# A change to a kernel

A Trainium2 kernel in raw Bass. Each change is traced through the code before it is run; then its result is given, and at the end why.

## The inputs

From the reference program:

~~~python
D_MODEL = 1024
BATCH = 1
SEQ = 256
DEPTH = 2
PLE_DIM = 256
D_FF = 2752
M_HEADS = 4
M_HEAD_DIM = 256
M_WIDTH = M_HEADS * M_HEAD_DIM
M_CHUNK = 64
CONV_K = 4
A_Q_HEADS = 16
A_KV_HEADS = 4
A_HEAD_DIM = 64
A_GROUP = A_Q_HEADS // A_KV_HEADS
A_WIDTH = A_Q_HEADS * A_HEAD_DIM
A_KV_WIDTH = A_KV_HEADS * A_HEAD_DIM
WINDOW = 128
A_BLOCK = 128
EPS = 1e-6
N_IN = 4 * M_WIDTH + 2 * M_HEADS + A_WIDTH + 2 * A_KV_WIDTH + 2 * D_MODEL
D_MIX = D_MODEL
A_DIM = D_MIX // 4
A_GROUPS = 4
A_CHUNK = 128
B_HEAD_DIM = 128
B_DIM = D_MIX // 2
B_HEADS = B_DIM // B_HEAD_DIM
B_CONV = 4
B_CHUNK = 64
C_HEAD_DIM = 64
C_DIM = D_MIX - A_DIM - B_DIM
C_HEADS = C_DIM // C_HEAD_DIM
C_CONFIGS = ((128, 1), (512, 4), (2048, 16))
C_QBLOCK = 128
ROPE_THETA = 10000.0
IN_SIZES = (A_DIM, A_DIM, 3 * B_DIM, B_DIM, B_HEADS, B_HEADS, C_DIM, C_DIM, C_DIM)
D_IN = sum(IN_SIZES)
D_FF_2 = ((8 * D_MODEL // 3 + 127) // 128) * 128
N_EXPERTS = 8
TOP_K = 2
N_DENSE = (DEPTH + 1) // 2
def setup_inputs(seed=0):
    out = dict(first_inputs(seed))
    for name, value in second_inputs(seed + 1).items():
        if name != "x":
            out[name + "_2"] = value
    return out
def setup_inputs(seed=0):
    import zlib
    import numpy as np
    out = dict(_drawn_inputs(seed))
    spreads = {}
    factors = {'ffn1_norm': 2.697,
     'm_conv_b': 8.0,
     'm_igate_b': 46.714,
     'm_out_norm': 3.387,
     'a_q_norm': 8.0,
     'a_k_norm': 6.312,
     'a_sinks': 31.293,
     'ple_norm': 4.234,
     'a_ln_g_2': 26.464,
     'a_ln_b_2': 25.271,
     'a_bs_2': 22.019,
     'b_norm_g_2': 7.558}
    for name, (base, spread) in spreads.items():
        noise = np.random.default_rng([zlib.crc32(name.encode()), seed]).standard_normal(out[name].shape)
        drawn = base * np.exp(spread * noise) if base else spread * noise
        out[name] = __import__('jax').numpy.asarray(drawn.astype(out[name].dtype))
    for name, factor in factors.items():
        out[name] = (out[name] * factor).astype(out[name].dtype)
    return out
~~~

## The kernel

This version passes the check below. Parts that the changes do not touch are left out, as marked.

~~~python
from contextlib import ExitStack, contextmanager
import numpy as np
import concourse.bass as bass
from concourse import mybir
F32 = mybir.dt.float32
F32R = mybir.dt.float32r
U32 = mybir.dt.uint32
ALU = mybir.AluOpType
ACT = mybir.ActivationFunctionType
AX = mybir.AxisListType
P = 128
T = 256
# ... lines 13 to 23 left out
CHUNKS = 11
# ... lines 25 to 30 left out
def ffn_stream(parts):
    chunks = [(g, u, d, at, c) for g, u, d, at in parts for c in range(CHUNKS)]
    out = []
    for k in range(len(chunks) + 2):
        if k < len(chunks):
            g, u, _, at, c = chunks[k]
            out += [((g, u), at, "gu", (c, 0)), ((g, u), at, "gu", (c, 1))]
        if k >= 2:
            _, _, d, at, c = chunks[k - 2]
# ... lines 40 to 71 left out
STEPS = EXPERTS * CHUNKS
TURN, GATHER, SCATTER = 2, 5, 3
def expert_slabs():
    out = []
    for k in range(STEPS + 2):
        if k < STEPS:
            out += [(k // CHUNKS, 3 * (k % CHUNKS)), (k // CHUNKS, 3 * (k % CHUNKS) + 1)]
        if k >= 2:
            out.append(((k - 2) // CHUNKS, 3 * ((k - 2) % CHUNKS) + 2))
# ... lines 81 to 147 left out
class Count:
# ... lines 149 to 152 left out
    def get(self, key):
        return self.n.get(key, 0)
    def add(self, key, k=1):
        self.n[key] = self.get(key) + k
# ... lines 157 to 165 left out
    def own(self, name):
        return self.at(name, self.get(("made", name)))
    def slab(self):
        return self.add("slab") - 1
    def due(self, m):
        out = []
        while self.get("conv") <= min(m, self.slabs - 1):
            out.append(self.add("conv") - 1)
        return out
    def align(self):
        for who in ("act_unit", "dve_unit"):
# ... lines 177 to 183 stand in the diff
gate_abs gate_ln rows_ready as_full as_max as_exp as_p aT_full aT_out av_full ha_out ha_hi ha_split tap_ready o_out num_full num_out
r_ready hn_std rq_full rq0_out rq_std hm_hi aks_ready v_ready conv_done qk_ready sqa_ready an_ready
arg_ready w_ready s_ready den_ready hm_ready sqm_ready sigo_ready hm_split sg_ready gated x2m_ready
sc_masked nmx_ready exp_ready p_ready pt_ready ha_ready psplit_ready out_done
tab_in gmlp_in gv_arg gv_std top_logits col_ready bc_ready dt_arg dt_ready ec_arg ec_ready g_ready xt_ready x_new ml_ready y_ready
eid_ready logits_out sel_ready oh_ready oht_ready y_out sc_full sc_done gelu_ready gv_ready ya_ready yp_ready cqk_ready rope_ready silz_ready qd_arg qd_exp qd_ready rv_ready u_got wt_ready
st_ready o_ready vn_ready top_arg top_exp comb_ready""".split()
def build(nc, stream, experts, x_t, p_t, params, rows_w, small_w, const, const2, gmlp_w, out, layers1=LAYERS, layers2=LAYERS):
# ... lines 192 to 196 left out
    with ctx:
# ... lines 198 to 206 left out
        S = {name: ctx.enter_context(nc.semaphore(name)) for name in SEMS}
# ... lines 208 to 211 left out
        U = sb("U", 2 * D)
# ... lines 213 to 219 left out
        par = sb("par", n_par)
# ... lines 221 to 232 left out
        ht3 = ht[:, :].rearrange("p (b d) -> p b d", b=2)
        u3 = U[:, :].rearrange("p (b d) -> p b d", b=2)
# ... lines 235 to 247 left out
        def prm(name, l, k=0, w=1, rows=P):
            o = PAR[name, l] + k
            return par[0:rows, o:o + w]
        off = [0]
        def cut(width, at=None):
            o = off[0] if at is None else at
            if at is None:
# ... lines 255 to 336 left out
            o, w = CONST2[name]
            return tab[:, o + first:o + first + (width or w)]
        def g4(t):
            return t.rearrange("p (h t) -> p h t", h=4)
        vtok = U[:, :].rearrange("p (s f) -> p s f", s=2)
        block = ctx.enter_context(nc.Block())
# ... lines 343 to 353 stand in the diff
            turns = n_dense // RAW
            with sp.Fori(1, turns) as i:
                for r in range(RAW):
                    load(i * RAW + r, r)
            for n in range(turns * RAW, n_dense):
                load(n, n % RAW)
            if order:
                sp.wait_ge(S["eid_ready"], 1)
                for j, (i, w) in enumerate(order):
                    if w == 0:
                        eid = sp.value_load(ids[0:1, ORDER[i]:ORDER[i] + 1], min_val=0, max_val=EXPERTS - 1)
                        number = {i: eid} if i == 0 else {i - 1: number[i - 1], i: eid}
                    sp.wait_ge(S["lo_done"], n_dense + max(j - RING + 1, 0))
                    sp.dma_start(ring[j % RING], experts[number[i], w]).then_inc(S[f"expert_in{j % RING}"], 16)
            normed = 4 * (4 * layers1 + 2 * layers2 + (1 if layers1 else 0))
            for b in range(2):
                sp.wait_ge(S["u_ready"], normed - 2 + 2 * b)
                sp.dma_start(out[:, b, :], ht3[:, b, :]).then_inc(S["out_done"], 16)
            sp.wait_ge(S["out_done"], 32)
        @block.gpsimd
        def _(pool):
# ... lines 375 to 377 left out
            nc.gpsimd.memset(eps[:, 1:2], EPS_LN).then_inc(S["setup_done"], 1)
        @block.tensor
        def _(pe):
# ... lines 381 to 388 left out
            def unit(who, freed_by):
                k = c.get(who + "_unit")
# ... lines 391 to 443 left out
                m.then_inc(S["slab_used"], 1)
            def turn_block(src, b):
                for dh in range(2):
                    pe.wait_ge(S["u_ready"], c.next("u_ready"))
                    bank = unit("dve", "x2_ready")
                    for j in range(4):
# ... lines 450 to 461 stand in the diff
                        bank = unit("act", "h_mul")
                        for i in range(KT):
# ... lines 464 to 469 stand in the diff
                                m.then_inc(S["slab_used"], 1)
                        m.then_inc(S["slab_used" if b else "g_full"], 1)
                def turn(k):
                    bank = unit("dve", "h_ready")
                    for b in range(2):
                        pe.wait_ge(S["h_mul"], c.next("h_mul"))
                        o = (k % 2) * 512 + b * T
                        for f in range(2):
                            m = pe.transpose(bank[:, f * T + b * P:f * T + (b + 1) * P],
                                             HF[c.block][:, o + f * P:o + (f + 1) * P], c1("ident"))
                    m.then_inc(S["t_full"], 1)
                def down(k):
                    pe.wait_ge(S["h_ready"], c.next("h_ready"))
                    row_tiles(h2v[:, k % 2], 0, k == 0, k == chunks - 1)
                for k in range(chunks + 2):
                    if k < chunks:
                        gate_up(k)
                    if 1 <= k <= chunks:
                        turn(k - 1)
                    if k >= 2:
                        down(k - 2)
            def moe():
                def source(i):
                    return x2v if i % 2 == 0 else mx3
                def gate_up(k):
                    i = k // CHUNKS
                    w = [slab(), None]
                    for b in range(BLOCKS[i]):
                        last = b == BLOCKS[i] - 1
                        bank = unit("act", "h_mul")
                        if k % CHUNKS == 0 and b == 0:
# ... lines 501 to 508 left out
                def turn(k):
                    nb = BLOCKS[k // CHUNKS]
# ... lines 511 to 518 left out
                def down(k):
                    i = k // CHUNKS
                    pe.wait_ge(S["h_ready"], c.next("h_ready"))
                    w = slab()
                    if k % CHUNKS == 0 and i:
                        pe.wait_ge(S["y_out"], c.next("y_out", 2 * BLOCKS[i - 1]))
                    for b in range(BLOCKS[i]):
                        for dh in range(2):
                            for f in range(2):
                                m = by_tokens(acc[:, 2 * b + dh, :], h2v[:, k % 2], f, b, w, f * D + dh * 512, 512,
                                              k % CHUNKS == 0 and f == 0, k % CHUNKS == CHUNKS - 1 and f == 1)
                            if k % CHUNKS == CHUNKS - 1 and b * 2 + dh < 2 * BLOCKS[i] - 1:
# ... lines 531 to 557 left out
                c.align()
                turn_onehot(0)
                pe.wait_ge(S["th_lo"], c.next("th_lo", 2))
                for g in range(2 * BLOCKS[0]):
                    gather(0, g)
                for k in range(STEPS + 2):
                    i, at = k // CHUNKS, k % CHUNKS
# ... lines 565 to 579 left out
                        scatter(EXPERTS - 1, t, dh, unit("dve", "sc_done") if t else acc[:, 2 + dh, :])
            def small_weights(bank):
                pe.wait_ge(S["sw_ready"], c.next("sw_ready"))
                pe.wait_ge(S["x2_ready"], c.next("x2_ready", 4))
                for k in range(KT):
                    o = k * GATES
                    m = mm3(bank[0:GATES, 0:T], swh[:, o:o + GATES], swl[:, o:o + GATES], x2v[:, 0, k, :], x2v[:, 1, k, :],
# ... lines 587 to 594 stand in the diff
                    pe.wait_ge(S["sqa_ready"], c.next("sqa_ready"))
                    o = (g + 1) % 2 * 512
                    for b in range(2):
                        for t in range(2):
                            m = mm(bank[:, 4 * b + 2 * t:4 * b + 2 * t + 2], sqa[:, o + t * T + b * P:o + t * T + (b + 1) * P],
                                   con[:, CONST["blk"][0]:CONST["blk"][0] + P:HEAD], True, True)
                    return m
# ... lines 602 to 674 left out
                for i in range(M_HEADS):
                    assert c.get("dve_unit") % 2 == 0
# ... lines 677 to 681 left out
                    if i:
                        assert c.get("act_unit") % 2 == HM_BANK[i - 1]
# ... lines 684 to 719 left out
                assert c.get("dve_unit") % 2 == HM_BANK[3]
# ... lines 721 to 723 left out
                    project("dve", "gated", x2mv, ready="hm_split" if j == 0 else None)
                    if j == 0:
                        attend1(3, 0)
                        attend1(3, 1)
                for j in range(4):
                    project("dve", "gated", ready="ha_split" if j == 0 else None)
# ... lines 730 to 737 stand in the diff
                for b in range(2):
                    for dh in range(2):
                        bank = unit("act", "pr_ready")
                        for f in range(2):
                            m = by_tokens(bank, psv, f, b, w, f * D + dh * 512, 512, f == 0, f == 1)
                        m.then_inc(S["act_full" if 2 * b + dh < 3 else "slab_used"], 1)
                    turn_block(u3, b)
# ... lines 745 to 782 left out
            def norm_pair(src):
                bank = unit("act", "std_ready")
                mm(bank, ones[:, 0:P], src, True, True).then_inc(S["act_full"], 1)
            def layer2(l):
# ... lines 787 to 812 left out
                def turned(src, ch):
                    bank = unit("dve", "rv_ready")
                    for h in range(4):
                        last = pe.transpose(bank[:, h * P:(h + 1) * P], at_chunk(qkvc, src + h, ch), c1("ident"))
# ... lines 817 to 820 left out
                c.add("att_unit", c.get("att_unit") % 2)
# ... lines 822 to 834 left out
                for level in range(1, 7):
# ... lines 836 to 863 left out
                    if level == 5:
# ... lines 865 to 874 left out
                        turned(8, 0)
                        turned(8, 1)
                    if level == 6:
                        attend(1, 2, lambda hh: hh, cv, ptb2[1], "att", "at_full")
                        turned(4, 0)
                        turned(4, 1)
# ... lines 881 to 915 left out
                row_tiles(x2mv, 2 * OUT_ORDER[0], True, False)
                pe.wait_ge(S["sq_ready"], c.next("sq_ready"))
                norm_pair(sqo[:, 512:1024])
                pe.wait_ge(S["ha_ready"], c.at("ha_ready", 2 * (l + 1)))
                row_tiles(x2mv, 2 * OUT_ORDER[1], False, False)
                pe.wait_ge(S["yp_ready"], c.next("yp_ready"))
# ... lines 922 to 933 stand in the diff
                pe.wait_ge(S["x2_ready"], c.at("x2_ready", c.get(("seen", "x2_ready")) + 4))
                bank = unit("dve", "logits_out")
                for k in range(KT):
                    o = k * EXPERTS
                    m = mm3(bank[0:EXPERTS, 0:T], swh[:, o:o + EXPERTS], swl[:, o:o + EXPERTS],
                            x2v[:, 0, k, :], x2v[:, 1, k, :], k == 0, k == KT - 1)
# ... lines 940 to 947 left out
                pe.wait_ge(S["sel_ready"], c.next("sel_ready"))
                bank = unit("dve", "dve_free")
                sel = comb[:, 16:32]
                mm(bank[:, 0:8], t2("causal"), sel[:, 0:8], True, True)
                mm(bank[:, 8:16], ones[:, 0:P], sel[:, 0:8], True, False)
                mm(bank[:, 8:16], t2("causal"), sel[:, 8:16], False, True)
# ... lines 954 to 960 stand in the diff
            if layers2:
                pe.wait_ge(S["tab_in"], 16)
            for l in range(layers2):
                c.block = 1
                layer2(l)
        @block.scalar
        def _(act):
            c = Count(act, n_dense)
            go = nc.scalar.activation
            def ahead(to):
                for m in c.due(to):
                    d = m % SPLIT
                    if m < n_dense:
                        act.wait_ge(S[f"slab_in{m % RAW}"], 16 * (m // RAW + 1))
                    else:
                        act.wait_ge(S[f"expert_in{(m - n_dense) % RING}"], 16 * ((m - n_dense) // RING + 1))
                    if m >= SPLIT:
                        act.wait_ge(S["slab_used"], c.at("slab_used", m - SPLIT + 1))
                    go(wh[:, d * SLAB:(d + 1) * SLAB], raw_at(m), ACT.Copy).then_inc(S["hi_done"], c.one("hi_done"))
# ... lines 980 to 983 left out
            def load_gain():
                row = c.add("row") - 1
                act.dma_start(gain3[:, row % 2, :], rows_w[row]).then_inc(S[f"row_in{row % 2}"], 16)
            def load_small(j):
                act.dma_start(swr[:, :], small_w[j]).then_inc(S["sw_in"], 16)
# ... lines 989 to 992 left out
            def x_hi(b):
                for dh in range(2):
                    act.wait_ge(S["t_full"], c.next("t_full"))
                    go(x2v[:, 0, 4 * dh:4 * dh + 4, b * P:(b + 1) * P],
                       dveb[:, dh, :].rearrange("p (k t) -> p k t", k=4), ACT.Copy).then_inc(S["x_hi"], c.one("x_hi"))
            def squares(b, wait=True):
                if wait:
                    act.wait_ge(S["resid"], c.next("resid", 2))
                if c.get(("made", "ss_ready")):
                    act.wait_ge(S["ss_ready"], c.own("ss_ready"))
                go(junk, ht3[:, b, :], ACT.Square, scale=float(D ** -0.5),
                   accum_out=ss[:, b:b + 1]).then_inc(S["ss_ready"], c.one("ss_ready"))
# ... lines 1005 to 1016 stand in the diff
                if full is None:
                    act.wait_ge(S["act_full"], c.next("act_full"))
                else:
                    act.wait_ge(S["slab_used"], c.at("slab_used", full + 1))
                return actb[:, k % 2, :]
            def stdbuf():
# ... lines 1023 to 1026 left out
            def ffn(chunks, scaled, beside=None):
                c.align()
                c.add("act_unit", 2 * chunks)
                ahead(c.get("slab") + 2)
                made = c.get(("seen", "h_mul"))
                n = c.get("slab")
                c.add("slab", 3 * chunks)
                for k in range(chunks + 2):
                    if k < chunks:
                        for b in range(2):
                            if b == 0:
                                act.wait_ge(S["g_full"], c.next("g_full"))
                                if scaled and k == 0:
                                    act.wait_ge(S["rinv_ready"], c.next("rinv_ready"))
                            else:
                                act.wait_ge(S["slab_used"], c.at("slab_used", n + 2))
                            if k >= 2:
                                act.wait_ge(S["h_mul"], c.at("h_mul", made + 2 * (k - 2) + b + 1))
                            o = (k % 2) * 512 + b * T
                            go(SIL[c.block][:, o:o + T], actb[:, b, 0:T], ACT.Silu,
                               scale=rinv_t[:, b:b + 1] if scaled else 1.0).then_inc(S["sil_ready"], c.one("sil_ready"))
                            ahead(n + 3 + b)
                        n += 2
                    if 1 <= k <= chunks:
                        act.wait_ge(S["t_full"], c.next("t_full"))
                        go(h2v[:, (k - 1) % 2, 0], dveb[:, (k - 1) % 2, :].rearrange("p (f t) -> p f t", f=2),
                           ACT.Copy).then_inc(S["h_hi"], c.one("h_hi"))
                    if k >= 2:
                        n += 1
                        if k < chunks:
                            ahead(n + 2)
                    if beside is not None:
                        beside(k)
                c.add(("seen", "h_mul"), 2 * chunks)
            def moe():
# ... lines 1062 to 1067 left out
                def slots_hi(i, g):
# ... lines 1069 to 1073 left out
                    go(x[:, 0, g * per:(g + 1) * per, 0:n], dveb[:, k % 2, :].rearrange("p (k t) -> p k t", k=per),
                       ACT.Copy).then_inc(S["x_hi"], c.one("x_hi"))
                def silu(k, b, full):
                    u = c.add("act_unit") - 1
                    if full is None:
# ... lines 1079 to 1081 left out
                    if k >= 2:
                        act.wait_ge(S["h_mul"], c.at("h_mul", made[0] + muls(k - 2) + min(b, BLOCKS[(k - 2) // CHUNKS] - 1) + 1))
# ... lines 1084 to 1086 left out
                def muls(k):
                    return sum(BLOCKS[j // CHUNKS] for j in range(k))
                c.align()
                made = [c.get(("seen", "h_mul"))]
                first = c.get("slab")
# ... lines 1092 to 1097 left out
                for k in range(STEPS + 2):
                    i = k // CHUNKS
# ... lines 1100 to 1110 left out
                    if 1 <= k <= STEPS:
                        u = c.add("dve_unit") - 1
                        w = BLOCKS[(k - 1) // CHUNKS] * P
# ... lines 1114 to 1116 left out
                    at = k % CHUNKS
# ... lines 1118 to 1122 left out
                    if k >= 2 and (k - 2) % CHUNKS == CHUNKS - 1:
                        j = (k - 2) // CHUNKS
                        if j:
                            act.wait_ge(S["sc_full"], c.at("sc_full", 4 * j))
                        for b in range(BLOCKS[j]):
                            for dh in range(2):
# ... lines 1129 to 1132 left out
                                go(yh[:, b * D + dh * 512:b * D + (dh + 1) * 512], acc[:, 2 * b + dh, :],
                                   ACT.Copy).then_inc(S["y_hi"], c.one("y_hi"))
                    if i + 1 < EXPERTS and at == TURN:
                        oht_copy(i + 1)
                    if 1 <= i < EXPERTS and SCATTER <= at < SCATTER + 4:
                        c.add("dve_unit")
                    if k == STEPS - 2:
                        load_gain()
# ... lines 1141 to 1156 stand in the diff
                    squares(b)
                    roots(b, 1)
                x_hi(0)
                x_hi(1)
                def evac(n):
                    k = c.get("act_unit")
# ... lines 1163 to 1227 left out
                def gate(dst, src):
                    go(dst, src, ACT.Sigmoid).then_inc(S["sg_ready"], c.one("sg_ready"))
# ... lines 1230 to 1233 left out
                                  scale=prm("m_out_norm", l, 2 * i + f))
                    last.then_inc(S["hm_hi"], c.one("hm_hi"))
                def heads_hi(g):
                    act.wait_ge(S["ha_out"], c.at("ha_out", 4 * l + g + 1))
                    go(x2v[:, 0, 2 * g:2 * g + 2, :], tiles(ha, 8)[:, 2 * g:2 * g + 2, :],
                       ACT.Copy).then_inc(S["ha_hi"], c.one("ha_hi"))
# ... lines 1240 to 1245 stand in the diff
                go(r(3), r(2), ACT.Exp, scale=-1.0).then_inc(S["act_step"], c.one("act_step"))
                act.wait_ge(S["act_step"], c.own("act_step"))
                go(r(4), r(3), ACT.Ln, bias=1.0).then_inc(S["gate_ln"], c.one("gate_ln"))
                ahead(n + 2)
                b = evac(n)
                go(ak, b, ACT.Copy)
# ... lines 1252 to 1338 left out
                load_gain()
                load_gain()
# ... lines 1341 to 1343 left out
                    heads_hi(g)
                ahead(n + 2)
                out1(3)
                heads_hi(3)
                for j in range(2):
                    slab()
# ... lines 1350 to 1355 stand in the diff
                roots(0, 2)
                act.dma_start(pf.rearrange("p (k t) -> p k t", k=2), p_t[l]).then_inc(S["p_in"], 16)
                if l + 1 < LAYERS:
                    load_gain()
                ffn(CHUNKS, True, lambda k: split_small() if k == 5 and l == LAYERS - 1 else None)
                c.align()
                n = slab()
                for b in range(2):
# ... lines 1364 to 1368 left out
                    x_hi(b)
                roots(0, 2)
                if l + 1 < LAYERS:
                    load_gain()
# ... lines 1373 to 1384 left out
            def square(dst, src):
                go(dst, src, ACT.Square).then_inc(S["sq_ready"], c.one("sq_ready"))
            def layer2(l):
                for j in range(6):
                    slab()
                    if j == 1:
                        act.wait_ge(S["gate_abs"], c.next("gate_abs"))
                        load_small(LAYERS + l + 1)
# ... lines 1393 to 1431 left out
                for level in range(1, 7):
# ... lines 1433 to 1450 left out
                    if level == 5:
                        probs(1)
                        load_gain()
                        load_gain()
# ... lines 1455 to 1461 left out
                OT4 = OT.rearrange("p (h t) -> p h t", h=4)
                for ch in range(2):
                    act.wait_ge(S["o_ready"], c.next("o_ready"))
                    square(g4(sqo[:, ch * 512:(ch + 1) * 512]), OT4[:, :, ch * P:(ch + 1) * P])
                    go(DT[:, ch * 512:(ch + 1) * 512], bank_in(), ACT.Sqrt, bias=eps[:, 0:1],
                       scale=1.0 / P).then_inc(S["std_ready"], c.one("std_ready"))
# ... lines 1468 to 1476 stand in the diff
                else:
                    load_gain()
                    load_gain()
                if l == LAYERS - 1:
# ... lines 1481 to 1493 stand in the diff
                layer1(l)
            c.align()
            x_hi(0)
            x_hi(1)
            if layers2:
                act.dma_start(tab, const2).then_inc(S["tab_in"], 16)
# ... lines 1500 to 1506 left out
        def _(dve):
# ... lines 1508 to 1510 left out
            def ahead(to):
                for m in c.due(to):
                    d = m % SPLIT * SLAB
                    dve.wait_ge(S["hi_done"], c.at("hi_done", m + 1))
                    TT(wl[:, d:d + SLAB], raw_at(m), asf(wh[:, d:d + SLAB]),
                       ALU.subtract).then_inc(S["lo_done"], c.one("lo_done"))
# ... lines 1517 to 1520 left out
            def bank_in(full=None):
                k = c.get("dve_unit")
                c.add("dve_unit")
                if full is None:
# ... lines 1525 to 1531 left out
            def split(dst, src, done, which=slice(None)):
                hi, lo = dst
                V.tensor_copy(hi, src).then_inc(S["dve_step"], c.one("dve_step"))
                dve.wait_ge(S["dve_step"], c.own("dve_step"))
                TT(lo, src, asf(hi), ALU.subtract).then_inc(S[done], c.one(done))
# ... lines 1537 to 1544 left out
            def x_lo(b):
                for dh in range(2):
                    dve.wait_ge(S["x_hi"], c.next("x_hi"))
                    k = slice(4 * dh, 4 * dh + 4)
                    o = slice(b * P, (b + 1) * P)
                    TT(x2v[:, 1, k, o], dveb[:, dh, :].rearrange("p (k t) -> p k t", k=4), asf(x2v[:, 0, k, o]),
                       ALU.subtract).then_inc(S["x2_ready"], c.one("x2_ready"))
            def acc_in(b, dh):
                if 2 * b + dh < 3:
                    dve.wait_ge(S["acc_full"], c.next("acc_full"))
                else:
                    dve.wait_ge(S["slab_used"], c.at("slab_used", c.get("slab")))
                return acc[:, 2 * b + dh, :]
            def add_acc(scale):
                def into(b):
                    for dh in range(2):
# ... lines 1561 to 1567 stand in the diff
                    if into is not None:
                        into(b)
                    for dh in range(2):
                        if into is not None:
# ... lines 1572 to 1577 stand in the diff
                dve.wait_ge(S["rinv_ready"], c.own("rinv_ready"))
            def rms_full(into):
                c.align()
                g = gain_row()
                for b in range(2):
                    into(b)
                    dve.wait_ge(S["dev_ready"], c.next("dev_ready"))
                    V.reciprocal(rinv_t[:, b:b + 1], dev[:, b:b + 1]).then_inc(S["dve_step"], c.one("dve_step"))
                    dve.wait_ge(S["dve_step"], c.own("dve_step"))
                    for dh in range(2):
                        STT(piece(u3, b, dh), piece(ht3, b, dh), rinv_t[:, b:b + 1], g[:, dh * 512:(dh + 1) * 512],
                            ALU.mult, ALU.mult).then_inc(S["u_ready"], c.one("u_ready"))
                x_lo(0)
                x_lo(1)
            def layer_norm(turned=True):
                c.align()
                g = gain_row()
                gb = gain_row()
                for b in range(2):
                    for dh in range(2):
                        a, h = acc_in(b, dh), piece(ht3, b, dh)
                        STT(h, h, ALPHA, a, ALU.mult, ALU.add).then_inc(S["resid"], c.one("resid"))
                    st, mv = st_t[:, 12 * b:12 * b + 12], mv_t[:, 2 * b:2 * b + 2]
                    for dh in range(2):
                        dve.wait_ge(S["resid"], c.at("resid", c.get(("made", "resid")) - 1 + dh))
                        m = V.bn_stats(st[:, 6 * dh:6 * dh + 6], piece(ht3, b, dh))
                    m.then_inc(S["dve_step"], c.one("dve_step"))
                    dve.wait_ge(S["dve_step"], c.own("dve_step"))
                    V.bn_aggr(mv, st).then_inc(S["var_ready"], c.one("var_ready"))
                    dve.wait_ge(S["var_ready"], c.own("var_ready"))
                    for dh in range(2):
                        m = STT(piece(u3, b, dh), piece(ht3, b, dh), mv[:, 0:1], g[:, dh * 512:(dh + 1) * 512],
# ... lines 1610 to 1623 stand in the diff
                ahead(c.get("slab") + 2)
                n = c.get("slab")
                c.add("slab", 3 * chunks)
                for k in range(chunks + 2):
                    if k < chunks:
                        for b in range(2):
                            dve.wait_ge(S["sil_ready"], c.next("sil_ready"))
                            o = (k % 2) * 512 + b * T
                            STT(HF[c.block][:, o:o + T], actb[:, b, T:2 * T], up_scale(k, b), SIL[c.block][:, o:o + T],
                                ALU.mult, ALU.mult).then_inc(S["h_mul"], c.one("h_mul"))
                            ahead(n + 3 + b)
                        n += 2
                    if 1 <= k <= chunks:
                        dve.wait_ge(S["h_hi"], c.next("h_hi"))
                        TT(h2v[:, (k - 1) % 2, 1], dveb[:, (k - 1) % 2, :].rearrange("p (f t) -> p f t", f=2),
                           asf(h2v[:, (k - 1) % 2, 0]), ALU.subtract).then_inc(S["h_ready"], c.one("h_ready"))
                    if k >= 2:
                        n += 1
                        if k < chunks:
                            ahead(n + 2)
                    if beside is not None:
                        beside(k)
            def moe():
# ... lines 1647 to 1653 left out
                def slots_lo(i, g):
# ... lines 1655 to 1658 left out
                    dve.wait_ge(S["x_hi"], c.next("x_hi"))
# ... lines 1660 to 1667 left out
                def add_up(i, t, dh, bank):
# ... lines 1669 to 1672 left out
                    STT(piece(u3, t, dh), bank, perm[:, 8 * t + r:8 * t + r + 1], piece(u3, t, dh),
                        ALU.mult, ALU.add).then_inc(S["sc_done"], c.one("sc_done"))
                c.align()
                first = c.get("slab")
# ... lines 1677 to 1683 left out
                for k in range(STEPS + 2):
                    i = k // CHUNKS
# ... lines 1686 to 1695 left out
                    if 1 <= k <= STEPS:
                        u = c.add("dve_unit") - 1
                        w = BLOCKS[(k - 1) // CHUNKS] * P
# ... lines 1699 to 1701 left out
                    at = k % CHUNKS
# ... lines 1703 to 1709 left out
                    if k >= 2 and (k - 2) % CHUNKS == CHUNKS - 1:
                        for b in range(BLOCKS[(k - 2) // CHUNKS]):
                            for dh in range(2):
                                f = slice(b * D + dh * 512, b * D + (dh + 1) * 512)
                                dve.wait_ge(S["y_hi"], c.next("y_hi"))
# ... lines 1715 to 1725 left out
            def last_norm():
# ... lines 1727 to 1729 left out
                for b in range(2):
                    st, mv = st_t[:, 12 * b:12 * b + 12], mv_t[:, 2 * b:2 * b + 2]
                    for dh in range(2):
                        m = V.bn_stats(st[:, 6 * dh:6 * dh + 6], piece(u3, b, dh))
# ... lines 1734 to 1737 left out
                    for dh in range(2):
                        m = STT(piece(ht3, b, dh), piece(u3, b, dh), mv[:, 0:1], g[:, dh * 512:(dh + 1) * 512],
# ... lines 1740 to 1745 left out
                    for dh in range(2):
                        h = piece(ht3, b, dh)
# ... lines 1748 to 1751 left out
            def conv(j, name, l, tile_count, bias=None):
                n = slab()
                b = bank_in(n)
                if c.get("convs") >= 2:
                    dve.wait_ge(S["qk_ready"], c.at("qk_ready", c.get("convs") - 1))
# ... lines 1757 to 1768 left out
                        last = STT(yy, b[:, t * T:(t + 1) * T - s], prm(name, l, (3 - s) * tile_count + k), yy,
                                   ALU.mult, ALU.add)
                    if s < 3:
                        last.then_inc(S["dve_step"], c.one("dve_step"))
                        dve.wait_ge(S["dve_step"], c.own("dve_step"))
                last.then_inc(S["conv_done"], c.one("conv_done"))
# ... lines 1775 to 1784 stand in the diff
                    return c.slab()
                def full(k):
                    dve.wait_ge(S["dve_full"], c.next("dve_full"))
                    return dveb[:, k, :]
                def step(op):
                    op.then_inc(S["dve_step"], c.one("dve_step"))
# ... lines 1791 to 1955 left out
                rms_late(add_acc(1.0))
                def p_split(k):
                    if k == 4:
                        dve.wait_ge(S["p_in"], 16 * (l + 1))
                        split((psv[:, 0], psv[:, 1]), pf.rearrange("p (k t) -> p k t", k=2), "psplit_ready")
                    if k == 5 and l == LAYERS - 1:
                        split_small()
# ... lines 1963 to 1969 stand in the diff
            def add_gated(b):
                for dh in range(2):
                    dve.wait_ge(S["sp_ready"], c.next("sp_ready"))
                    dve.wait_ge(S["pr_ready"], c.next("pr_ready"))
                    s = piece(sgp.rearrange("p (b d) -> p b d", b=2), b, dh)
                    TT(s, s, piece(prp.rearrange("p (b d) -> p b d", b=2), b, dh), ALU.mult).then_inc(S["ple_mul"], c.one("ple_mul"))
                    dve.wait_ge(S["ple_mul"], c.own("ple_mul"))
                    h = piece(ht3, b, dh)
                    TT(h, h, s, ALU.add).then_inc(S["resid"], c.one("resid"))
            def scores_in(i, b, mask, sinks, banks=None):
# ... lines 1980 to 1982 left out
                for half in range(2):
                    if banks is not None:
                        dve.wait_ge(S["at_full"], c.next("at_full"))
                    bb = (bank_in() if banks is None else banks[:, half, :])[:, 0:2 * nk * P].rearrange("p (h k) -> p h k", h=2)
# ... lines 1987 to 1991 left out
                if sinks is not None:
# ... lines 1993 to 2014 left out
            def heads_out(dst, tile, b, bank=None):
                if bank is not None:
                    dve.wait_ge(S["at_full"], c.next("at_full"))
                bb = (bank_in() if bank is None else bank)[:, 0:2 * P].rearrange("p (k t) -> p k t", k=2)
# ... lines 2019 to 2024 left out
            def layer2(l):
# ... lines 2026 to 2045 left out
                def norm_qk(j):
                    dve.wait_ge(S["std_ready"], c.next("std_ready"))
                    s = stdbuf()
                    if c.get(("made", "an_ready")):
# ... lines 2050 to 2054 left out
                for j in range(2, 6):
                    conv(j, "conv_w_2", l, 12)
                    if j == 2:
                        dve.wait_ge(S["qk_ready"], c.at("qk_ready", c.get("convs") - 1))
# ... lines 2059 to 2096 left out
                for level in range(1, 7):
# ... lines 2098 to 2102 left out
                    if level == 1:
                        dve.wait_ge(S["cqk_ready"], c.next("cqk_ready", 2))
                        for j in range(2):
# ... lines 2106 to 2109 left out
                            if c.get(("made", "rope_ready")):
# ... lines 2111 to 2180 left out
                else:
                    ffn(CHUNKS, lambda k, b: 1.0, lambda k: split_small() if k == 5 else None)
# ... lines 2183 to 2210 left out
            def route():
                for t in range(2):
                    last = TS(u3[:, t, :], ht3[:, t, :], ALPHA, None, ALU.mult)
                last.then_inc(S["dve_step"], c.one("dve_step"))
                dve.wait_ge(S["dve_step"], c.own("dve_step"))
                for t in range(2):
                    dve.wait_ge(S["th_hi"], c.next("th_hi"))
                    TT(tl[:, t, :], ht3[:, t, :], asf(th[:, t, :]), ALU.subtract).then_inc(S["th_lo"], c.one("th_lo"))
# ... lines 2219 to 2289 left out
            if layers1:
                c.align()
                for b in range(2):
                    for dh in range(2):
                        dve.wait_ge(S["sp_ready"], c.next("sp_ready"))
                        dve.wait_ge(S["pr_ready"], c.next("pr_ready"))
                        s, h = piece(sgp.rearrange("p (b d) -> p b d", b=2), b, dh), piece(ht3, b, dh)
# ... lines 2297 to 2299 left out
                x_lo(0)
                x_lo(1)
# ... lines 2302 to 2310 left out
def _launch(inputs, layers1, layers2, bacc, run):
# ... lines 2312 to 2329 left out
    slabs = np.zeros((EXPERTS, 3 * CHUNKS, P, SLAB), np.float32)
    for e in range(EXPERTS):
        gate, up, down = (inputs[name][0, e] for name in ("moe_w_gate_2", "moe_w_up_2", "moe_w_down_2"))
        for c in range(CHUNKS):
# ... lines 2334 to 2340 left out
    params = np.zeros((P, n_par), np.float32)
    def put(name, l, v):
        params[:v.shape[0], PAR[name, l]:PAR[name, l] + v.shape[1]] = v
    def feat(v):
        return v.reshape(-1, P).T
    for l in range(LAYERS):
# ... lines 2347 to 2352 left out
        for name in ("m_fgate_b", "b_dt_bias_2"):
            params[32:36, PAR[name, l]] = inputs[name][l]
# ... lines 2355 to 2372 left out
    arrays = {
# ... lines 2374 to 2376 left out
        "params": params, "rows_w": rows_w, "small_w": small, "const": const, "const2": const2, "gmlp_w": gm,
# ... lines 2378 to 2384 left out
~~~

## The check

Each version is built for the chip and then run in the instruction-level simulator with its race detector on. The run must end, and the outputs must be finite and agree with the reference within bounds. A version can fail by a data race, a semaphore race, a deadlock, NaN or inf, wrong values, a read of memory that it has not written, or a refusal by the build. The simulator fills memory that was never written with NaN and refuses most reads of bytes that still belong to an earlier tile. The race detector takes semaphore waits and drains, with what follows from them, as order. Queue order serves between TensorE's matmuls and transposes, except in the row-tile case below; on another engine it does not order a compute instruction's write after an earlier compute instruction's read, whatever the distance. It also counts as data races, when nothing orders them, two engines on one PSUM bank and 32-partition quadrant, reads included; two matmuls from different row tiles of one tiling mode into one bank and quadrant; and two Pool instructions in which different Q7 cores both read or both write the same 16 partitions, the cores being counted from each operand's start partition. A wait on an engine's compute instruction covers its earlier compute instructions. Most reads of SBUF or PSUM bytes last written under another tensor's name are refused, padding included.

## Change 1, to the kernel above

~~~diff
--- before.py
+++ after.py
@@ -177,7 +177,7 @@
             if self.get(who) % 2:
                 self.add(who)
 SEMS = """slab_in0 slab_in1 slab_in2 hi_done lo_done at_full ap_full slab_used expert_in0 expert_in1 expert_in2 expert_in3
-expert_in4 expert_in5 expert_in6 th_hi th_lo y_hi setup_in setup_done p_in
+expert_in4 expert_in5 expert_in6 th_hi th_lo y_hi setup_in par_in setup_done p_in
 row_in0 row_in1 var_ready dev_ready sw_in sw_hi sw_ready acc_full g_full t_full u_ready x_hi h_hi ss_ready rinv_ready pr_ready sp_ready ple_mul
 act_step dve_step act_full dve_full act_free dve_free
 sq_ready std_ready std_taken x2_ready resid sil_ready h_mul h_ready
@@ -343,11 +343,11 @@
         @block.sync
         def _(sp):
             sp.dma_start(ht3, x_t).then_inc(S["setup_in"], 16)
-            sp.dma_start(par[:, :], params).then_inc(S["setup_in"], 16)
             sp.dma_start(con[:, :], const).then_inc(S["setup_in"], 16)
             raw3 = raw[:, :].rearrange("p (r f) -> p r f", r=RAW)
             for r in range(RAW):
                 sp.dma_start(raw3[:, r, :], stream[r]).then_inc(S[f"slab_in{r}"], 16)
+            sp.dma_start(par[:, :], params).then_inc(S["par_in"], 16)
             def load(n, r):
                 sp.wait_ge(S["lo_done"], n - RAW + 1)
                 sp.dma_start(raw3[:, r, :], stream[n]).then_inc(S[f"slab_in{r}"], 16)
@@ -450,12 +450,12 @@
                         m = pe.transpose(bank[:, j * P:(j + 1) * P],
                                          src[:, b, dh * 512 + j * P:dh * 512 + (j + 1) * P], c1("ident"))
                     m.then_inc(S["t_full"], 1)
-            def turn_tokens(src):
+            def turn_tokens(src, blocks=2):
                 c.align()
-                turn_block(src, 0)
-                turn_block(src, 1)
-            def ffn(chunks):
-                c.align()
+                for b in range(blocks):
+                    turn_block(src, b)
+            def ffn(src, chunks):
+                turn_tokens(src, 1)
                 def gate_up(k):
                     w = [slab(), None]
                     for b in range(2):
@@ -464,6 +464,8 @@
                             if k == 0 and i % 4 == 0:
                                 pe.wait_ge(S["x2_ready"], c.next("x2_ready"))
                             if b == 0 and i == 4:
+                                if k == 0:
+                                    turn_block(src, 1)
                                 w[1] = slab()
                             m = by_tokens(bank, x2v, i, b, w[i // 4], i % 4 * 512, 512, i == 0, i == KT - 1)
                             if b == 1 and i == 3:
@@ -587,8 +589,7 @@
                             k == 0, k == KT - 1)
                 m.then_inc(S["dve_full"], 1)
             def layer1(l):
-                turn_tokens(u3)
-                ffn(CHUNKS)
+                ffn(u3, CHUNKS)
                 turn_tokens(u3)
                 small_weights(unit("dve", "dve_free"))
                 def query_sums(bank, g):
@@ -730,8 +731,7 @@
                 for j in range(4):
                     pe.wait_ge(S["x2m_ready"], c.next("x2m_ready"))
                     row_tiles(x2mv, 2 * j, j == 0, j == 3)
-                turn_tokens(u3)
-                ffn(CHUNKS)
+                ffn(u3, CHUNKS)
                 c.align()
                 pe.wait_ge(S["psplit_ready"], c.next("psplit_ready"))
                 w = slab()
@@ -922,12 +922,12 @@
                 pe.wait_ge(S["yp_ready"], c.next("yp_ready"))
                 row_tiles(x2mv, 2 * OUT_ORDER[2], False, False)
                 row_tiles(x2mv, 2 * OUT_ORDER[3], False, True)
-                turn_tokens(ht3)
                 if l == LAYERS - 1:
+                    turn_tokens(ht3)
                     route()
                     moe()
                 else:
-                    ffn(CHUNKS)
+                    ffn(ht3, CHUNKS)
                     turn_tokens(ht3)
             def route():
                 pe.wait_ge(S["sw_ready"], c.next("sw_ready"))
@@ -954,7 +954,7 @@
                 mm(bank[:, 16:24], ones[:, 0:P], sel[:, 0:8], True, False)
                 mm(bank[:, 16:24], ones[:, 0:P], sel[:, 8:16], False, True).then_inc(S["dve_full"], 1)
             pe.wait_ge(S["setup_done"], c.at("setup_done", 1))
-            pe.wait_ge(S["setup_in"], 48)
+            pe.wait_ge(S["setup_in"], 32)
             for l in range(layers1):
                 layer1(l)
             turn_tokens(ht3)
@@ -1005,12 +1005,14 @@
             def roots(b, n):
                 act.wait_ge(S["ss_ready"], c.own("ss_ready"))
                 go(dev[:, b:b + n], ss[:, b:b + n], ACT.Sqrt, bias=eps[:, 0:1]).then_inc(S["dev_ready"], c.one("dev_ready"))
-            def deviations():
+            def deviations(turned=True):
                 c.add(("seen", "acc_full"), 3)
                 for b in range(2):
                     act.wait_ge(S["var_ready"], c.next("var_ready"))
                     go(dev[:, b:b + 1], mv_t[:, 2 * b + 1:2 * b + 2], ACT.Sqrt,
                        bias=eps[:, 1:2]).then_inc(S["dev_ready"], c.one("dev_ready"))
+                    if turned:
+                        x_hi(b)
             def bank_in(full=None):
                 k = c.get("act_unit")
                 c.add("act_unit")
@@ -1141,16 +1143,21 @@
                         load_gain()
             def layer1(l):
                 if l == 0:
+                    load_gain()
                     act.wait_ge(S["setup_done"], c.at("setup_done", 1))
-                    act.wait_ge(S["setup_in"], 48)
-                    load_gain()
-                    load_gain()
-                    load_small(0)
+                    act.wait_ge(S["setup_in"], 32)
                 c.align()
+                if l:
+                    ahead(c.get("slab") + 1)
                 for b in range(2):
                     squares(b, l > 0)
                     x_hi(b)
+                    if b == 0 and l == 0:
+                        ahead(1)
                 roots(0, 2)
+                if l == 0:
+                    load_gain()
+                    load_small(0)
                 ffn(CHUNKS, True, lambda k: split_small() if k == 5 else None)
                 c.align()
                 for b in range(2):
@@ -1240,6 +1247,8 @@
                 gm = lambda i: sgm[:, i * 512:(i + 1) * 512]
                 ga = lambda i: sga[:, i * 512:(i + 1) * 512]
                 r = lambda k: rows8[0:4, k * T:(k + 1) * T]
+                if l == 0:
+                    act.wait_ge(S["par_in"], 16)
                 n = take()
                 act.wait_ge(S["gate_abs"], c.next("gate_abs"))
                 load_small(l + 1)
@@ -1350,6 +1359,7 @@
                 for j in range(8):
                     slab()
                 c.align()
+                ahead(c.get("slab") + 1)
                 for b in range(2):
                     squares(b)
                     x_hi(b)
@@ -1468,9 +1478,8 @@
                 for j in range(4):
                     slab()
                 c.align()
+                ahead(c.get("slab") + 1)
                 deviations()
-                x_hi(0)
-                x_hi(1)
                 if l == LAYERS - 1:
                     for b in range(2):
                         go(th[:, b, :], ht3[:, b, :], ACT.Copy).then_inc(S["th_hi"], c.one("th_hi"))
@@ -1481,13 +1490,12 @@
                     act.wait_ge(S["top_arg"], c.next("top_arg"))
                     go(comb[:, 32:34], comb[:, 34:36], ACT.Exp).then_inc(S["top_exp"], c.one("top_exp"))
                     moe()
-                    deviations()
+                    deviations(False)
                 else:
                     ffn(CHUNKS, False, lambda k: split_small() if k == 5 else None)
                     c.align()
+                    ahead(c.get("slab") + 1)
                     deviations()
-                    x_hi(0)
-                    x_hi(1)
             def conv_out(j):
                 go(QKC[c.block][:, j * 512:(j + 1) * 512], CACC[c.block][:, (j % 2) * 512:(j % 2 + 1) * 512], ACT.Silu).then_inc(S["qk_ready"], c.one("qk_ready"))
             for l in range(layers1):
@@ -1561,7 +1569,7 @@
                         a, h = acc_in(b, dh), piece(ht3, b, dh)
                         STT(h, a, scale, h, ALU.mult, ALU.add).then_inc(S["resid"], c.one("resid"))
                 return into
-            def rms_late(into):
+            def rms_late(into, early=True):
                 c.align()
                 g = gain_row()
                 for b in range(2):
@@ -1572,6 +1580,14 @@
                             dve.wait_ge(S["resid"], c.at("resid", c.get(("made", "resid")) - 1 + dh))
                         TT(piece(u3, b, dh), piece(ht3, b, dh), g[:, dh * 512:(dh + 1) * 512],
                            ALU.mult).then_inc(S["u_ready"], c.one("u_ready"))
+                    if into is None:
+                        if b:
+                            x_lo(0)
+                            ahead(c.get("slab") + 1)
+                            x_lo(1)
+                        continue
+                    if b == 0 and early:
+                        ahead(c.get("slab") + 1)
                     x_lo(b)
                 dve.wait_ge(S["dev_ready"], c.next("dev_ready"))
                 V.reciprocal(rinv_t, dev).then_inc(S["rinv_ready"], c.one("rinv_ready"))
@@ -1610,14 +1626,17 @@
                                 ALU.subtract, ALU.mult)
                     m.then_inc(S["dve_step"], c.one("dve_step"))
                     dve.wait_ge(S["dve_step"], c.own("dve_step"))
+                    if b and turned:
+                        x_lo(0)
                     dve.wait_ge(S["dev_ready"], c.next("dev_ready"))
                     V.reciprocal(rinv_t[:, b:b + 1], dev[:, b:b + 1]).then_inc(S["dve_step"], c.one("dve_step"))
                     dve.wait_ge(S["dve_step"], c.own("dve_step"))
                     for dh in range(2):
                         STT(piece(ht3, b, dh), piece(u3, b, dh), rinv_t[:, b:b + 1], gb[:, dh * 512:(dh + 1) * 512],
                             ALU.mult, ALU.add).then_inc(S["u_ready"], c.one("u_ready"))
+                    if b == 0:
+                        ahead(c.get("slab") + 1)
                 if turned:
-                    x_lo(0)
                     x_lo(1)
             def ffn(chunks, up_scale, beside=None):
                 c.align()
@@ -1775,10 +1794,12 @@
             def layer1(l):
                 if l == 0:
                     dve.wait_ge(S["setup_done"], c.at("setup_done", 1))
-                    dve.wait_ge(S["setup_in"], 48)
-                rms_late(add_gated if l else None)
+                    dve.wait_ge(S["setup_in"], 32)
+                rms_late(add_gated if l else None, l > 0)
                 ffn(CHUNKS, of_token, lambda k: split_small() if k == 5 else None)
                 rms_full(add_acc(0.5))
+                if l == 0:
+                    dve.wait_ge(S["par_in"], 16)
                 r = lambda k: rows8[0:4, k * T:(k + 1) * T]
                 fx, ig, ab, ln, lf, F, g = (r(k) for k in (0, 1, 2, 4, 5, 6, 7))
                 def take():
@@ -1963,7 +1984,7 @@
                 ffn(CHUNKS, of_token, p_split)
                 late = add_acc(0.5)
                 slab()
-                rms_late(late)
+                rms_late(late, False)
                 for j in range(4):
                     slab()
                 c.add(("seen", "acc_full"), 3)
~~~

### Trace

1. Hunks in order.
- SEMS gains `par_in`.
- SP moves the `par` DMA behind the `RAW` slab loads and onto `par_in`, so `setup_in` tops out at 32.
- `turn_tokens` takes `blocks`. `ffn(src, chunks)` on PE turns block 0 up front and block 1 inside `gate_up(0)`, at `b == 0 and i == 4`.
- PE call sites in both layers follow. The PE `setup_in` wait becomes 32.
- ACT: `deviations(turned)` calls `x_hi(b)`. Layer-1 start-up is reordered and `ahead(c.get("slab") + 1)` is added in five places. `par_in` waits are added.
- DVE: `rms_late(into, early)` and `layer_norm` place `ahead` earlier, and `layer_norm` also `x_lo(0)`. There is a `par_in` wait after the first `rms_full`.

2. Setup: is `setup_in >= 32` complete? Only the `ht3` and `con` DMAs now increment it, 16 each, so 32 means both have landed in full. The Trainium skill says two DMAs sharing a semaphore mix their partial counts, but only the total is awaited. All three printed waits are 32.

3. `par`: who reads it before `par_in`? DVE's `rms_late`, `ffn` and `rms_full` as printed use gains from `rows_w`, `rinv_t` and `mv_t`, with no `prm`. DVE waits `par_in` 16 right after `rms_full(add_acc(0.5))`. ACT's first calls use `eps` and `rinv_t`, and it waits before `n = take()`. The helper bodies between are definitions, partly left out. Later layers follow those waits on each engine's queue. SP issues the DMA after three slab loads that carry no wait, so it always starts.

4. Layer 1, l = 0, first trips.
- DVE, `into is None`: b=0 posts `u_ready` 2, then `continue`. b=1 posts `u_ready` 4, then `x_lo(0)`.
- PE turns block 0 on `u_ready` and raises `t_full` twice.
- ACT: `squares(0, False)`, `x_hi(0)`, then `ahead(1)`. Slabs 0 and 1 need only `slab_in0` and `slab_in1`, both loaded unconditionally, giving `hi_done` 2.
- DVE finishes `x_lo(0)` (`x2_ready` 2), then `ahead(0 + 1)` gives `lo_done` 2.

5. Can PE reach `turn_block(src, 1)`? It needs slab 0 (converted in step 4), `x2_ready` 1 at i=0 and 2 at i=4 (both from `x_lo(0)`), and `u_ready` for block 1. All come without block 1's turn. It then raises `t_full`; ACT's `x_hi(1)` and DVE's `x_lo(1)` give `x2_ready` 3 and 4, which b=1 awaits at i=0 and i=4. Slab 1 was converted before `x_lo(1)`, so PE's second `slab()` is met too. The start runs through.

6. Second FFN and l > 0: is slab 0 of the FFN ready before block 1 is turned? ACT executes `ahead(c.get("slab") + 1)` before the squares. DVE's `rms_late(add_acc(1.0))` has `early` true, and `rms_late(add_gated, l > 0)` has it true for l > 0. Both call `ahead` at b=0 after `u_ready`, then `x_lo(0)`.
The slab counter is the consumed total, as `acc_in` itself uses `c.at("slab_used", c.get("slab"))`. The new slabs' `slab_used` needs refer to slabs at least one ring back, whose matmuls precede the turn on PE. Raw slots were reloaded on `lo_done` of slabs already used.

7. The call with `early` false: `rms_late(late, False)` follows the second FFN. Its PE counterpart is the `pr_ready` loop ending in `turn_block(u3, b)`, with no gate slab in between. PE takes `w = slab()` before that loop and asks for no further slab until both turns. No cycle arises.

8. Layer norm, ordinary trip.
- ACT: `ahead`, `var_ready` b=0, Sqrt, `x_hi(0)`.
- DVE: b=0 residual, `var_ready`, `dev_ready`, `u_ready` 2, `ahead`; b=1 residual and `var_ready`, subtract, then `x_lo(0)`.
ACT's next wait is `var_ready` b=1, posted before DVE blocks in `x_lo(0)`. DVE's `dev_ready` b=1 comes after ACT's `x_hi(0)`, which needs only PE's block 0 transposes of `ht3`. Then `ht3` b=1, `u_ready`, the block 1 turn inside `gate_up`, and `x_lo(1)`. At the second norm `turn_tokens(ht3)` does both blocks in the same order.

9. Banks. `align()` makes the DVE units even; block 0 takes banks 0 and 1, block 1 the same two after `x2_ready` from `x_lo(0)` through `unit("dve", "x2_ready")`. `x_hi` and `x_lo` read `dveb[:, dh]`, matching. The open accumulation in the `act` bank is not touched: the skill's PSUM page makes a clearing matmul act on its own bank only, and the transposes write `dveb`. The dropped second `align()` in PE's `ffn` changes no act parity, since turning adds only DVE units.

10. `x2v`: block 1 is written while block 0's matmuls run. `x_hi(1)` writes columns `P:2P`, while `by_tokens(bank, x2v, i, 0, ...)` takes block 0. On PE the old readers of block 1 are earlier instructions, which the `t_full` wait covers.

11. Last layer: `ahead(c.get("slab") + 1)` before the routing. Could ACT wait on `expert_in0`, whose DMA waits for `eid_ready`, produced after this norm? `due` stops at `min(m, self.slabs - 1)`, and ACT builds `Count(act, n_dense)`. If that argument is `slabs`, the call yields nothing past `n_dense - 1`. The constructor and the lines in `moe` that lift the limit are left out, so this closes only on the printed argument.

12. Gains and small weights: the first `load_gain()` fills slot 0 and the second slot 1, now after `roots`. `rms_full` reads slot 1 through `gain_row()`, whose wait is left out but counted per row as before. `load_small(0)` precedes `split_small` at k == 5. `deviations(False)` after `moe` pairs with `last_norm`, which the printed lines show writing `ht3` without `x_lo`.

13. Weighing: no printed line leaves an access unordered. The riskiest new place is the block 1 turn between two halves of a gate sum, closed by the early `ahead` on both ACT and DVE. The remaining exposure is a deadlock at the last layer's norm if the slab cap is not `n_dense`; the printed `Count(act, n_dense)` speaks against it. The forecast is a pass.

Verdict before the run: it passes the check (chance of passing: 80 in 100).

### Result

The version passed the check. It also gave the right result on a Trainium2 chip.

## Why change 1 passed

A near version deadlocked:

~~~text
DeadlockException: Deadlock detected!
simulate(): machine quiescent with 22 timeline(s) still parked — deadlock:
  core 0 I-1769: parked on SemWait { wait: SyncWait { sync_type: semaphore, id: 118, ant_name: Some("setup_in"), wait_mode: sem_ge_imm, wait_value: Some(48), wait_reg: None }, receive_overhead_ns: 12 }
  core 0 I-19774: parked on SemWait { wait: SyncWait { sync_type: semaphore, id: 131, ant_name: Some("t_full"), wait_mode: sem_ge_imm, wait_value: Some(1), wait_reg: None }, receive_overhead_ns: 8 }
[cut]
~~~

From that version to this one:

~~~diff
--- before.py
+++ after.py
@@ -955,5 +955,5 @@
                 mm(bank[:, 16:24], ones[:, 0:P], sel[:, 8:16], False, True).then_inc(S["dve_full"], 1)
             pe.wait_ge(S["setup_done"], c.at("setup_done", 1))
-            pe.wait_ge(S["setup_in"], 48)
+            pe.wait_ge(S["setup_in"], 32)
             for l in range(layers1):
                 layer1(l)
~~~

The change leaves `setup_in` only two producers, the `ht3` and `con` loads. Each ends in `.then_inc(S["setup_in"], 16)`, so the count stops at 32. The `par` load now feeds `par_in`. Every wait on `setup_in` therefore has to fall from 48 to 32, and PE's line `pe.wait_ge(S["setup_in"], 32)` is the one the near version missed.

The rule is in the code: a `wait_ge` above the sum of all increments never returns. The Trainium skill's DMA page adds that each DMA's full increment is 16, so 32 also means that both loads have landed.

The message fits. I-1769 is parked on `setup_in` with `wait_value: Some(48)`, the value on PE's line there. PE then never transposes. I-19774, parked on `t_full` at 1, is likely ACT's first `x_hi(0)`, which waits for PE's first turn.

In this version PE passes at 32. Block 0 is turned, and `ahead(1)` on ACT with `ahead(c.get("slab") + 1)` between `x_lo(0)` and `x_lo(1)` on DVE convert slabs 0 and 1 before block 1 is needed. That keeps block 1's turn, now inside `gate_up(0)`, from closing a cycle. The `par` reads move behind `par_in` at 16. The version also gave the right result on the chip.

The trace in hindsight. Step 2 decided it: two increments of 16 against three waits of 32. Steps 4 to 6 rightly clear the delayed block 1 turn.

Step 3 is false where it says `rms_late`, `ffn` and `rms_full` use "`rinv_t` and `mv_t`": the printed bodies use `rinv_t` and `dev`. `mv_t` stands in `layer_norm` and `last_norm`. The conclusion about `par` is unaffected.

Step 1 miscounts on ACT: the diff adds `ahead(c.get("slab") + 1)` there in four places, the fifth call being `ahead(1)`, and it adds one `par_in` wait, not several. Nothing later rests on that count.

Step 11 rested on the left-out `Count` constructor and `moe` lines, and step 12 partly on the left-out `gain_row` and `last_norm` lines. The passing run settles the deadlock doubt at the last layer's norm, which step 13 kept open; it does not show which left-out line caps the slabs.

To carry over. When a DMA is moved off a shared semaphore, re-add the increments left on it and compare the total with the wait on every engine; one wait kept at the old total hangs that engine and those that depend on it.
